# A change to a kernel

A Trainium2 kernel in raw Bass. Each change is traced through the code before it is run; then its result is given, and at the end why.

## The inputs

From the reference program:

~~~python
D_MODEL = 1024
BATCH = 1
SEQ = 256
DEPTH = 1
DEC_BATCH = 1
DEC_SEQ = 1024
PAST_LEN = 512
GRID_W = 64
D_A = D_MODEL
A_GROUPS = 4
A_CHUNK = 128
D_B = D_MODEL
POOL_WINDOWS = (2, 4, 8, 16)
B_GROUPS = len(POOL_WINDOWS)
B_GW = D_B // B_GROUPS
RET_HEADS = 4
RET_DV = D_MODEL // RET_HEADS
RET_DK = RET_DV // 2
RET_CHUNK = 128
PEER_HEADS = 8
PEER_NKEYS = 128
PEER_EXPERTS = PEER_NKEYS * PEER_NKEYS
PEER_DKEY = 256
PEER_TOPK = 16
PEER_BLOCK = 128
N_BRANCH = 3
EPS = 1e-6
IN_SPLITS = (D_A, D_A, D_B, RET_HEADS * RET_DK, RET_HEADS * RET_DK, RET_HEADS * RET_DV,
             RET_HEADS * RET_DV, RET_HEADS * RET_DV, N_BRANCH * D_MODEL)
IN_COLS = sum(IN_SPLITS)
IN_OFFSETS = tuple(int(o) for o in np.cumsum(IN_SPLITS)[:-1])
kernel_name = 'hybrid_gmlp_pool_retention_peer_flow_step'
_drawn_inputs = setup_inputs
def setup_inputs(seed: int = 0) -> dict:
    key = jax.random.key(seed)
    ks = jax.random.split(key, 21)
    f32 = jnp.float32
    nrm = lambda k, shape, s: jax.random.normal(k, shape, f32) * s
    base_logit = jnp.log(2.0 ** (5.0 + jnp.arange(RET_HEADS, dtype=f32)) - 1.0)
    return {
        'x_prompt': nrm(ks[0], (BATCH, SEQ, D_MODEL), 1.0),
        'x_sample': nrm(ks[1], (DEC_BATCH, DEC_SEQ, D_MODEL), 1.0),
        'state_ret': nrm(ks[2], (DEC_BATCH, DEPTH, 2, RET_HEADS, RET_DK, RET_DV), 1.0),
        'c': nrm(ks[3], (DEC_BATCH, D_MODEL), 1.0),
        'c_ctx': nrm(ks[4], (D_MODEL,), 1.0),
        'w_mod': nrm(ks[5], (DEPTH, D_MODEL, 6 * D_MODEL), 0.5 * D_MODEL ** -0.5),
        'b_mod': nrm(ks[6], (DEPTH, 6 * D_MODEL), 0.01),
        'norm_g': 1.0 + nrm(ks[7], (DEPTH, 2, D_MODEL), 0.02),
        'w_in': nrm(ks[8], (DEPTH, D_MODEL, IN_COLS), D_MODEL ** -0.5),
        'w_out': nrm(ks[9], (DEPTH, D_MODEL, D_MODEL), D_MODEL ** -0.5),
        'gmlp_ws': nrm(ks[10], (DEPTH, A_GROUPS, A_CHUNK, A_CHUNK), 0.5 * A_CHUNK ** -0.5),
        'gmlp_b': 1.0 + nrm(ks[11], (DEPTH, A_GROUPS, A_CHUNK), 0.02),
        'gmlp_ln_g': 1.0 + nrm(ks[12], (DEPTH, D_A), 0.02),
        'pool_w': nrm(ks[13], (DEPTH, B_GROUPS, B_GW, B_GW), B_GW ** -0.5),
        'pool_scale': 1.0 + nrm(ks[14], (DEPTH, D_B), 0.02),
        'ret_decay': base_logit[None, None, :] + nrm(ks[15], (DEPTH, 2, RET_HEADS), 0.1),
        'peer_wq': nrm(ks[16], (DEPTH, D_MODEL, PEER_HEADS * PEER_DKEY), D_MODEL ** -0.5),
        'peer_subkeys': nrm(ks[17], (DEPTH, PEER_HEADS, 2, PEER_NKEYS, PEER_DKEY // 2), (PEER_DKEY // 2) ** -0.5),
        'peer_u': nrm(ks[18], (DEPTH, PEER_EXPERTS, D_MODEL), D_MODEL ** -0.5),
        'peer_v': nrm(ks[19], (DEPTH, PEER_EXPERTS, D_MODEL), 0.5),
        'final_norm_g': 1.0 + nrm(ks[20], (D_MODEL,), 0.02),
    }
def setup_inputs(seed=0):
    import zlib
    import numpy as np
    out = dict(_drawn_inputs(seed))
    spreads = {}
    factors = {'gmlp_b': 200.0,
     'gmlp_ln_g': 200.0,
     'pool_scale': 140.678,
     'final_norm_g': 26.975,
     'state_ret': 23.272,
     'peer_wq': 5.366,
     'peer_subkeys': 5.408,
     'peer_u': 6.06,
     'peer_v': 5.387}
    for name, (base, spread) in spreads.items():
        noise = np.random.default_rng([zlib.crc32(name.encode()), seed]).standard_normal(out[name].shape)
        drawn = base * np.exp(spread * noise) if base else spread * noise
        out[name] = __import__('jax').numpy.asarray(drawn.astype(out[name].dtype))
    for name, factor in factors.items():
        out[name] = (out[name] * factor).astype(out[name].dtype)
    return out
~~~

## The kernel

This version passes the check below. Parts that the changes do not touch are left out, as marked.

~~~python
from contextlib import ExitStack
from dataclasses import dataclass
import numpy as np
import concourse.bass as bass
from concourse import mybir
ALU = mybir.AluOpType
ACT = mybir.ActivationFunctionType
AX = mybir.AxisListType
F32 = mybir.dt.float32
U32 = mybir.dt.uint32
P = 128
D = 1024
KD = D // P
CTX = 256
LAT = 1024
T = CTX + LAT
NC = T // P
CC = CTX // P
EPS = 1e-6
GRID_W = 64
WINDOWS = (2, 4, 8, 16)
G = len(WINDOWS)
GW = D // G
HEADS = 4
DK = 128
DV = 256
PH = 8
NK = 128
TOP = 16
# ... lines 30 to 35 stand in the diff
TMPS = 3
INS = 4
LHS = 8
KEEP = 6
ROWS = P
NR = NC * ROWS
ACT_LAG, PE_LAG = 1, 3
RANK_LAG = 3
LAST_PACE = 2.9
STAGES = ((0, 1), tuple(range(CC, NC)))
GROUPS = ((0, 1), (2, 3), (4, 5, 6), (7, 8, 9))
ORDER = tuple(c for cs in GROUPS for c in cs)
BASE = tuple(sum(len(cs) for cs in GROUPS[:k]) for k in range(len(GROUPS) + 1))
# ... lines 49 to 51 left out
    at = np.arange(n)
    return ((at[:, None] >= at[None, :] - a) & (at[:, None] <= at[None, :] + b)).astype(np.float64)
def pool_constants():
    rows = LAT // GRID_W
# ... lines 56 to 65 left out
def pool_sources(g, half):
    w = WINDOWS[g]
    a, b = w // 2, w - 1 - w // 2
    rows = LAT // GRID_W
    first, last = half * rows // 2 - a, (half + 1) * rows // 2 - 1 + b
    return range(max(first, 0) // 2, min(last, rows - 1) // 2 + 1)
def mirrored(G_, it, r):
    n = len(STAGES[G_])
    return it if r == 0 else n - 1 - it
# ... lines 75 to 85 stand in the diff
def gate_loads(p):
    return 1 + sum(of_latents(ORDER[n]) != of_latents(ORDER[n - 1]) for n in range(1, p + 1))
# ... lines 88 to 109 left out
class Plan:
    def __init__(self):
        self.front, self.units, self.last, self.at, self.ins = [], [], {}, {}, []
        self.tiles = self.norms = self.squares = self.gates = self.silus = 0
        self.scans = self.states = self.pools = 0
        self.ready, self.prepared, self.filler = {}, {}, iter(())
# ... lines 116 to 118 left out
    def add(self, kind, n=0, unit=None, unit_tiles=None, pe=0.0, act=0.0, dve=0.0, **kw):
        ev = Event(kind, n=n, t=self.tiles if n else -1, cost=(pe, act, dve), **kw)
        if unit is not None:
            if not self.units or self.units[-1] != unit:
                self.units.append(unit)
                ev.first = True
            ev.u = len(self.units) - 1
            self.last[ev.u] = self.tiles + (unit_tiles or n) - 1
        self.tiles += n
        self.front.append(ev)
        return ev
    def norm(self, ev):
        ev.q, self.norms = self.norms, self.norms + 1
    def square(self, ev):
        ev.s, self.squares = self.squares, self.squares + 1
    def gate(self, ev):
        ev.x, self.gates = self.gates, self.gates + 1
    def silu(self, ev):
        ev.y, self.silus = self.silus, self.silus + 1
    def takes(self, ev, what):
        ev.e = len(self.ins)
        self.ins.append(what)
    def hs(self, p):
        ev = self.add("hs", i=p, act=2.6, dve=2.6)
# ... lines 143 to 150 left out
    def fold(self, n):
        self.at["fold", n] = self.add("fold", 1, j=n, pe=1.2, dve=.2).t
    def stage(self, G_):
        cs = STAGES[G_]
# ... lines 155 to 193 left out
        for _ in self.filler:
            pass
        self.norm(self.add("on", g=G_, act=.2, dve=.4))
        step = 0
# ... lines 198 to 214 left out
    def fill(self):
        for _ in range(2):
# ... lines 217 to 219 left out
        ev = self.add("pw", n, g=G_, i=what[0], j=what[1], z=step, y=self.pools, pe=1.8 * n, dve=.7 * n)
        self.pools += n
        self.at["pw", G_, step] = ev.t + n - 1
    def group(self, k):
        cs = GROUPS[k]
# ... lines 225 to 230 left out
        ev = self.add("ln1", g=k, dve=.5)
# ... lines 232 to 295 left out
    def query(self, k, m):
        n, pairs = len(GROUPS[k]), 4 * len(GROUPS[k])
        tiles = (m < pairs) + (1 <= m <= pairs) + (2 <= m <= pairs + 1)
        ev = self.add("wq", tiles, ("wq", m // n, k) if m < pairs else None, unit_tiles=1, g=k, i=m,
                      pe=7.0 * (m < pairs) + 1.6 * (1 <= m <= pairs) + 1.0 * (m >= 2), act=1.2)
        if 2 <= m:
            self.at["rank", k, m - 2] = ev.t + tiles - 1
# ... lines 303 to 308 left out
    def ranking(self, k):
        cs = GROUPS[k]
        n, pairs = len(cs), 4 * len(cs)
        for m in range(RANK_LAG if k else 0):
            self.query(k, m)
            yield
        for m in range(pairs):
            if k and m + RANK_LAG < pairs + 2:
                self.query(k, m + RANK_LAG)
                yield
# ... lines 319 to 334 stand in the diff
            if p < 4:
                ev = self.add("mod", 1, ("wmod", p), j=p, pe=4.5, act=.6)
                self.at["mod", p] = ev.t
                if p:
                    self.fold(p - 1)
        self.fold(3)
# ... lines 341 to 351 left out
        for n, ev in enumerate(self.front):
# ... lines 353 to 355 left out
        start = {k: next(n for n, ev in enumerate(self.front) if ev.kind == "ln1" and ev.g == k)
                 for k in range(len(GROUPS))}
        for e, n in enumerate(takes):
            k = self.front[n].g
            at = start[k]
            if e >= INS:
                at = max(at, takes[e - INS])
# ... lines 363 to 369 stand in the diff
            total = sum(wall[a:b])
            rows = min(len(cs) * ROWS, total / LAST_PACE if k == len(GROUPS) - 1 else len(cs) * ROWS)
            spent = 0.0
            for n in range(a, b):
                spent += wall[n]
                due[n + 1] = BASE[k] * ROWS + rows * spent / total
        self.loaded, self.tail, self.x_at, self.gt_at, row = set(), [], 0, 0, 0
        for n, ev in enumerate(self.front):
# ... lines 378 to 387 left out
    def slot(self, R):
        return R % FEW if R < self.few else (FEW + R - self.few) % SLOTS
# ... lines 390 to 396 left out
    def row(self, R, n):
        self.events.append(Event("row", i=R))
        for ev in self.tail[:1]:
# ... lines 400 to 418 stand in the diff
        if p < NC and rows >= p * ROWS + 12:
            self.gt_at += 1
            if p == 0 or gate_loads(p) > gate_loads(p - 1):
                self.events.append(Event("ldg", p=p, c=ORDER[p]))
        p = self.x_at
        if p < NC and rows >= p * ROWS + 24:
            self.events.append(Event("ldx", p=p, c=ORDER[p]))
            self.x_at += 1
class Steps:
    def __init__(self, eng, sem):
        self.eng, self.sem, self.n = eng, sem, 0
    def step(self, ins):
        self.n += 1
        return ins.then_inc(self.sem, 1)
    def settle(self):
        if self.n:
            self.eng.wait_ge(self.sem, self.n)
    def link(self, ins):
        self.step(ins)
        self.settle()
def build(nc, a):
    plan = Plan()
    units, last, at, ins = plan.units, plan.last, plan.at, plan.ins
    with ExitStack() as ctx:
        def sb(name, shape, dt=F32):
            return ctx.enter_context(nc.sbuf_tensor(name, shape, dt))
# ... lines 445 to 466 left out
        S = view(12 * D, D, "p (r b d) -> p r b d", r=2, b=2)
# ... lines 468 to 487 left out
        inb = sb("inb", [P, INS, UW])
        junk = inb[:, 0:2, :].rearrange("p a n -> p (a n)")
# ... lines 490 to 504 stand in the diff
        cond = sb("cond", [P, KD * 2])
        sel = sb("sel", [P, 2])
# ... lines 507 to 526 left out
        mv = sb("mv", [P, 3, 2])
# ... lines 528 to 536 left out
        bp = sb("bp", [P, TOP], U32)
        ab = sb("ab", [P, 2, TOP], U32)
        abf = sb("abf", [P, 2, TOP])
        picked = sb("picked", [P, 2, TOP])
        iota16 = sb("iota16", [P, TOP])
        nmax = sb("nmax", [P, 2, 2])
# ... lines 543 to 548 stand in the diff
        hTd = nc.dram_tensor("hT_scratch", [NC, P, KD, P], F32, kind="Internal").ap()
        od = nc.dram_tensor("o_scratch", [NC, HEADS, P, 2, DV], F32, kind="Internal").ap()
        yd = nc.dram_tensor("pool_scratch", [NC, P, D], F32, kind="Internal").ap()
        x1d = nc.dram_tensor("x1_scratch", [NC, P, D], F32, kind="Internal").ap()
        h2d = nc.dram_tensor("h2_scratch", [NC, P, D], F32, kind="Internal").ap()
        m8d = nc.dram_tensor("mask_scratch", [HEADS, P, UW], F32, kind="Internal").ap()
        modd = nc.dram_tensor("mod_scratch", [8, D], F32, kind="Internal").ap()
# ... lines 556 to 562 stand in the diff
        full = [sem(f"full_{b}") for b in range(BANKS)]
        freed = [sem(f"freed_{b}") for b in range(BANKS)]
        unit_in = [sem(f"unit_in_{b}") for b in range(2)]
# ... lines 566 to 571 left out
        h2R_in = [sem(f"h2R_in_{b}") for b in range(2)]
        row_in = [sem(f"row_in_{b}") for b in range(SLOTS)]
        acc_free = [s["acc0_free"], s["acc1_free"]]
        def filled(eng, t):
            eng.wait_ge(full[t % BANKS], t // BANKS + 1)
        def emptied(eng, t):
            eng.wait_ge(freed[t % BANKS], t // BANKS + 1)
# ... lines 579 to 581 left out
            return 16 * sum(transfers(n) for n in range(u % 2, u + 1, 2))
        def before(G_, ctx_count, lat_count):
# ... lines 584 to 589 stand in the diff
        block = ctx.enter_context(nc.Block())
        @block.sync
        def _(sp):
            def load_unit(u):
# ... lines 594 to 608 left out
                else:
                    src = {"wmod": ("wmod", n), "head": ("whead", 2 * n), "head2": ("whead", 2 * n + 1),
# ... lines 611 to 621 left out
            for ev in plan.events:
# ... lines 623 to 677 left out
                elif k == "gin":
                    g = ev.g
                    cs = GROUPS[g]
# ... lines 681 to 701 left out
                elif k == "ln1":
                    g = ev.g
                    if g < 2:
                        G_ = FIRST[g]
# ... lines 706 to 724 left out
                for e in ev.loads:
# ... lines 726 to 728 left out
                    if what == "o":
                        src = od[c, n].rearrange("p r d -> p (r d)")
                    elif what == "yb":
                        src = yd[c][:, n * UW:(n + 1) * UW]
                    else:
                        src = a["x"][c][:, n * UW:(n + 1) * UW]
                    sp.dma_start(inb[:, e % INS, :], src).then_inc(in_in[e % INS], 16)
# ... lines 736 to 738 left out
        def _(pool):
# ... lines 740 to 754 left out
            st.step(g.iota(colf[:, 0:1], [[0, 1]], base=P - 1, channel_multiplier=-1,
                           allow_small_or_imprecise_dtypes=True))
            st.step(g.iota(colf[:, 1:2], [[0, 1]], base=0, channel_multiplier=1,
                           allow_small_or_imprecise_dtypes=True))
            st.step(g.iota(iota16[:, :], [[1, TOP]], base=0, channel_multiplier=0,
                           allow_small_or_imprecise_dtypes=True))
# ... lines 761 to 770 stand in the diff
            st.step(g.tensor_scalar(relf, relf, 0.0, None, ALU.max))
            st.step(g.tensor_scalar(relb, relb, 0.0, None, ALU.max))
            st.settle()
            pool.sem_inc(s["pool_consts"], 1)
            pool.wait_ge(s["exps_done"], 1)
            for h in range(HEADS):
                st.step(g.affine_select(out=m8[:, h, 0:P], in_=m8[:, h, 0:P], compare_op=ALU.is_ge,
                                        fill=0.0, base=0, pattern=[[1, P]], channel_multiplier=-1))
                st.step(g.affine_select(out=m8[:, h, P:2 * P], in_=m8[:, h, P:2 * P], compare_op=ALU.is_ge,
                                        fill=0.0, base=0, pattern=[[-1, P]], channel_multiplier=1))
# ... lines 781 to 793 stand in the diff
                    out=slot(R), out_offset=None, in_=a["peer"],
                    in_offset=bass.IndirectOffsetOnAxis(ap=idxR[:, p % KEEP, g2, col:col + 1], axis=0),
                ).then_inc(row_in[plan.slot(R)], 16)
        @block.scalar
        def _(eng):
            st = Steps(eng, s["act_step"])
            A_ = nc.scalar.activation
# ... lines 801 to 806 left out
            A_(scond[:, :, 0:2], cond.rearrange("p (k j) -> p k j", k=KD), ACT.Silu).then_inc(s["silu_done"], 1)
            eng.wait_ge(s["decay_in"], 1)
            A_(lg[:, 1, :], lg[:, 0, :], ACT.Exp, scale=-1.0).then_inc(s["lg_exp"], 1)
            eng.wait_ge(s["lg_u"], 1)
            A_(lg[:, 3, :], lg[:, 2, :], ACT.Ln).then_inc(s["lg_ln"], 1)
            eng.wait_ge(s["lg_done"], 1)
            eng.wait_ge(s["pool_consts"], 1)
            for r in range(2):
                for h in range(HEADS):
                    n = r * HEADS + h
                    col = lg[:, 5, n:n + 1]
# ... lines 818 to 822 left out
            eng.sem_inc(s["exps_done"], 1)
            def row(R):
                p, g2, pair, col, _ = row_of(R)
                n = R % LHS
                eng.wait_ge(s["gsm_done"], pair_number(p, pair) + 1)
                eng.wait_ge(s["dot_done"], R + 1)
                st.link(A_(gelus[:, n:n + 1], dots[:, n:n + 1], ACT.Gelu_apprx_tanh))
                st.link(A_(wgts[:, n:n + 1], gelus[:, n:n + 1], ACT.Copy,
                           scale=gsmR[:, p % KEEP, g2, col:col + 1]))
                if R >= LHS:
                    eng.wait_ge(s["row_free"], R - LHS + 1)
                A_(lhs[:, n, :], fold[:, :], ACT.Copy, scale=wgts[:, n:n + 1]).then_inc(s["w_done"], 1)
            def exps(z):
                b = z % 2
                eng.wait_ge(s["top_done"], 2 * z + 2)
# ... lines 838 to 840 left out
                last_exp.then_inc(s["exp_done"], 1)
            def root(q, n):
                eng.wait_ge(s["ms_done"], q + 1)
                A_(stds[:, q % 4, 0:n], mss[:, q % 4, 0:n], ACT.Sqrt).then_inc(s["std_done"], 1)
            for ev in plan.events:
                k, t = ev.kind, ev.t
                if k == "row":
                    if 0 <= ev.i - ACT_LAG < NR:
# ... lines 849 to 867 stand in the diff
                    if ev.p:
                        eng.wait_ge(s["y_out"], 16 * ev.p)
                    eng.dma_start(yb[:, :], x1d[ev.c]).then_inc(s["yx_in"], 16)
                elif k == "fa":
                    eng.wait_ge(s["y_sum"], ev.p + 1)
                    st.link(A_(ps[:, 1, :], yb[:, 0:UW], ACT.Square, accum_out=ysq[:, 0:1]))
                    A_(ps[:, 1, :], yb[:, UW:D], ACT.Square, accum_out=ysq[:, 1:2]).then_inc(s["y_sq"], 1)
                elif k == "fb":
                    eng.wait_ge(s["y_ms"], ev.p + 1)
                    A_(ysq[:, 4:5], ysq[:, 3:4], ACT.Sqrt).then_inc(s["y_std"], 1)
                elif k == "fc":
                    eng.wait_ge(s["y_done"], ev.p + 1)
                    eng.dma_start(a["y"][ev.c], yb[:, :]).then_inc(s["y_out"], 16)
# ... lines 881 to 888 left out
                elif k == "ht":
                    G_ = int(ev.i > 0)
# ... lines 891 to 905 left out
                elif k in ("hq", "hk"):
# ... lines 907 to 918 left out
                    A_(dst[:, ev.j * w:(ev.j + 1) * w], bank(t)[:, 0:w], ACT.Copy,
                       scale=1.0 if k == "hq" else float(DK ** -0.5)).then_inc(freed[t % BANKS], 1)
# ... lines 921 to 924 left out
                elif k == "sA":
# ... lines 926 to 934 left out
                    for r in range(2):
                        e = A_(kd[:, ev.i % 2, r, :], bank(t)[:, r * P:(r + 1) * P], ACT.Copy,
                               scale=kdec[:, r * HEADS + ev.h:r * HEADS + ev.h + 1])
# ... lines 938 to 955 left out
                elif k == "on":
                    eng.wait_ge(s["ms_done"], ev.q + 1)
                    here = slice(STAGES[ev.g][0], STAGES[ev.g][-1] + 1)
# ... lines 959 to 990 left out
                elif k == "rg":
# ... lines 992 to 994 left out
                    A_(tmp[:, ev.x % TMPS, :], bank(t), ACT.Tanh, scale=0.5).then_inc(s["gate_done"], 1)
                elif k == "tr":
                    filled(eng, t)
                    A_(mT[:, ev.j * UW:(ev.j + 1) * UW], bank(t), ACT.Copy).then_inc(freed[t % BANKS], 1)
                elif k == "h2a":
                    eng.wait_ge(s["in_free"], at["wo", ev.g, 1, len(GROUPS[ev.g]) - 1] + 1)
                    eng.wait_ge(s["sq_done"], ev.s)
                    A_(junk, X1[:, ev.i, :], ACT.Square, accum_out=sqs[:, ev.s % 4, 0:1]).then_inc(s["sq_done"], 1)
                elif k == "h2b":
                    root(ev.q, 1)
                elif k == "h2c":
                    for b in range(2):
                        filled(eng, t + b)
                        A_(h2T[:, ev.i, 4 * b:4 * b + 4, :], bank(t + b).rearrange("p (k n) -> p k n", k=4),
                           ACT.Copy).then_inc(freed[(t + b) % BANKS], 1)
                elif k == "wq":
                    m, pairs = ev.i, 4 * len(GROUPS[ev.g])
                    if m < pairs:
                        filled(eng, t)
                        A_(qp[:, m % 2, :], bank(t), ACT.Copy).then_inc(freed[t % BANKS], 1)
                    if 1 <= m <= pairs:
                        t1 = t + (m < pairs)
                        filled(eng, t1)
                        A_(qpT[:, (m - 1) % 2, :], bank(t1), ACT.Copy).then_inc(freed[t1 % BANKS], 1)
                    if ev.g == 0 and m >= 2:
                        t2 = at["rank", 0, m - 2]
                        filled(eng, t2)
# ... lines 1022 to 1027 stand in the diff
        def _(pe):
            mm, transpose = nc.tensor.matmul, nc.tensor.transpose
            def room(t):
                if t >= BANKS:
                    pe.wait_ge(freed[t % BANKS], t // BANKS)
            def group(out, pairs):
                for n, (lhsT, rhs) in enumerate(pairs):
                    done = mm(out, lhsT, rhs, start=n == 0, stop=n == len(pairs) - 1)
# ... lines 1036 to 1049 stand in the diff
            for ev in plan.events:
                k, t = ev.kind, ev.t
                if k == "row":
# ... lines 1053 to 1058 left out
                if k == "mod":
# ... lines 1060 to 1064 left out
                    done.then_inc(full[t % BANKS], 1)
                elif k == "late":
                    room(t)
                    w2 = ring[:, ev.u % 2, :].rearrange("p (m k n) -> p m k n", m=2, k=KD)
                    for m in range(2):
                        for kk in (0, 2, 4, 6, 1, 3, 5, 7):
# ... lines 1071 to 1076 stand in the diff
                    emptied(pe, at["mod", ev.j])
                    for b in range(4):
                        done = mm(bank(t)[:, 2 * b:2 * b + 2], modrow[:, ev.j % 2, b * P:(b + 1) * P], sel[:, :],
                                  start=True, stop=True)
                    done.then_inc(full[t % BANKS], 1)
                elif k == "pack":
                    room(t)
                    pe.wait_ge(s["pk_done"], 1)
                    transpose(bank(t)[0:HALF, 0:P], pk.rearrange("p j v b -> p (j v b)"),
                              ident[:, :]).then_inc(full[t % BANKS], 1)
                elif k == "ht":
# ... lines 1088 to 1093 left out
                    done.then_inc(full[t % BANKS], 1)
                elif k in ("hq", "hk"):
                    room(t)
                    n = min(UW, width[ev.g])
                    if ev.g:
                        pe.wait_ge(s["hl_in"], 16 * (NC - CC))
# ... lines 1100 to 1102 left out
                    group(bank(t)[:, 0:n], [(w[:, kk, c0:c0 + P], hT[ev.g][:, kk, ev.j * n:(ev.j + 1) * n])
                                            for kk in range(KD)]).then_inc(full[t % BANKS], 1)
# ... lines 1105 to 1112 left out
                elif k == "sA":
                    cs = [mirrored(ev.g, ev.i, r) for r in range(2)]
# ... lines 1115 to 1123 left out
                    for r in range(2):
                        here = slice(cs[r] * P, (cs[r] + 1) * P)
# ... lines 1126 to 1128 left out
                elif k == "sB":
                    cs = [mirrored(ev.g, ev.i, r) for r in range(2)]
# ... lines 1131 to 1171 left out
                elif k == "pw":
# ... lines 1173 to 1175 left out
                    for n in range(ev.n):
                        room(t + n)
                        for c2 in range(2):
                            pairs = []
                            for b in range(2):
                                if ev.g:
                                    src = tmp[:, (2 * ev.z + b) % TMPS, (2 * n + c2) * P:(2 * n + c2 + 1) * P]
# ... lines 1183 to 1201 left out
                elif k == "mix":
                    pe.wait_ge(s["zv_done"], ev.p + 1)
                    for j in range(2):
                        room(t + j)
                        for b in range(2):
                            g2 = 2 * j + b
# ... lines 1208 to 1236 left out
                elif k == "wq":
# ... lines 1238 to 1256 left out
                    if 2 <= m <= 4 * n + 1:
                        pair = (m - 2) // n
# ... lines 1259 to 1266 left out
        def _(dve):
            st = Steps(dve, s["dve_step"])
# ... lines 1269 to 1272 left out
            dve.sem_inc(s["decay_in"], 1)
            dve.wait_ge(s["lg_exp"], 1)
            st.link(v.tensor_scalar(lg[:, 2, :], lg[:, 1, :], 1.0, None, ALU.add))
            dve.sem_inc(s["lg_u"], 1)
# ... lines 1277 to 1284 left out
            dve.sem_inc(s["lg_done"], 1)
            def mod_columns(t, first_block):
                filled(dve, t)
                v.tensor_tensor(mod[:, first_block:first_block + 4, :],
                                bank(t)[:, 0:8].rearrange("p (b j) -> p b j", b=4),
                                bmod[:, first_block:first_block + 4].unsqueeze(2).to_broadcast([P, 4, 2]),
                                ALU.add).then_inc(freed[t % BANKS], 1)
            def mean_squares(q, n):
                v.tensor_scalar(mss[:, q % 4, 0:n], sqs[:, q_square[q] % 4, 0:n], 1.0 / D, EPS, ALU.mult,
                                ALU.add).then_inc(s["ms_done"], 1)
            q_square = {ev.q: ev.s for ev in plan.front if ev.q >= 0 and ev.s >= 0}
            def inverse_roots(q, n):
                dve.wait_ge(s["std_done"], q + 1)
# ... lines 1298 to 1309 stand in the diff
                st.link(v.max(out_v[:, 0:8], values))
                st.step(v.max_index(out_i[:, 0:8], out_v[:, 0:8], values))
                st.link(v.match_replace(spare, out_v[:, 0:8], values, LOWEST))
                st.link(v.max(out_v[:, 8:16], spare))
                st.link(v.max_index(out_i[:, 8:16], out_v[:, 8:16], spare))
            def rank_sides(ev):
# ... lines 1316 to 1323 left out
                if ev.g and ev.j:
                    dve.sem_inc(freed[ev.y % BANKS], 1)
            def rank_sums(ev):
                b, hd = ev.z % 2, ev.j
# ... lines 1328 to 1332 left out
                v.tensor_scalar(nmax[:, b, hd:hd + 1], best[:, 0:1], -1.0, None, ALU.mult
                                ).then_inc(s["top_done"], 1)
            def experts(ev):
# ... lines 1336 to 1338 left out
                st.link(v.tensor_copy(abf[:, :, :], ab[:, :, :]))
                st.link(v.tensor_tensor(hot[:, :, :, :],
                                        abf[:, :, :].unsqueeze(3).to_broadcast([P, 2, TOP, TOP]),
                                        iota16[:, :].unsqueeze(1).unsqueeze(1).to_broadcast([P, 2, TOP, TOP]),
                                        ALU.is_equal))
# ... lines 1344 to 1373 stand in the diff
                    if ev.i < NR:
                        row(ev.i)
# ... lines 1376 to 1392 stand in the diff
                    dve.sem_inc(s["acc1_free"], 1)
                    st.link(v.tensor_tensor(ysq[:, 2:3], ysq[:, 0:1], ysq[:, 1:2], ALU.add))
                    v.tensor_scalar(ysq[:, 3:4], ysq[:, 2:3], 1.0 / D, EPS, ALU.mult,
                                    ALU.add).then_inc(s["y_ms"], 1)
                elif k == "fb":
                    dve.wait_ge(s["y_std"], ev.p + 1)
                    st.link(v.reciprocal(ysq[:, 5:6], ysq[:, 4:5]))
                    v.scalar_tensor_tensor(out=yb[:, :], in0=yb[:, :], scalar=ysq[:, 5:6], in1=fg[:, :],
                                           op0=ALU.mult, op1=ALU.mult).then_inc(s["y_done"], 1)
                elif k == "hs":
# ... lines 1403 to 1405 left out
                    for c in range(2):
                        here = xin[ev.i][:, c, :]
                        done = v.tensor_scalar(here, here, rsts[:, ev.q % 4, c:c + 1], None, ALU.mult)
                    done.then_inc(s["x_done"], 1)
                elif k == "fold":
                    mod_columns(t, 4 * ev.j)
                    if ev.j == 3:
                        emptied(dve, t)
                        v.scalar_tensor_tensor(out=s1[:, :, :], in0=mod[:, 8:16, :], scalar=1.0,
                                               in1=ng[:, 0:8].unsqueeze(2).to_broadcast([P, KD, 2]),
                                               op0=ALU.add, op1=ALU.mult).then_inc(s["mod_done"], 1)
# ... lines 1417 to 1472 left out
                elif k == "on":
                    here = slice(STAGES[ev.g][0], STAGES[ev.g][-1] + 1)
# ... lines 1475 to 1479 left out
                elif k == "pw":
# ... lines 1481 to 1484 left out
                    scale = psc[:, ev.i * GW:(ev.i + 1) * GW].unsqueeze(1).to_broadcast([P, 2, GW])
# ... lines 1486 to 1518 left out
                elif k == "mix":
                    dve.wait_ge(s["tmp_free"], at["ga", ev.g, 1, ev.i] + 1)
                    for j in range(2):
                        filled(dve, t + j)
                        for b in range(2):
                            g2 = 2 * j + b
# ... lines 1525 to 1532 left out
                elif k == "rg":
# ... lines 1534 to 1539 left out
                    for r in range(2):
                        part = slice(r * DV, (r + 1) * DV)
# ... lines 1542 to 1558 left out
                elif k == "gb":
# ... lines 1560 to 1562 left out
                    v.scalar_tensor_tensor(out=gate, in0=gate, scalar=1.0, in1=inb[:, ev.e % INS, :],
                                           op0=ALU.add, op1=ALU.mult).then_inc(s["in_free"], 1)
# ... lines 1565 to 1567 left out
                elif k == "wo":
                    dst = X1[:, ev.i, ev.j * UW:(ev.j + 1) * UW]
                    filled(dve, t)
                    dve.wait_ge(s["gm_in"], 48 * (ev.g + 1))
                    v.tensor_tensor(dst, bank(t), gmod[:, 0, ev.j * UW:(ev.j + 1) * UW], ALU.mult
                                    ).then_inc(freed[t % BANKS], 1)
# ... lines 1574 to 1580 left out
                elif k == "h2b":
# ... lines 1582 to 1589 left out
                    v.tensor_tensor(h, h, gmod[:, 2, :], ALU.add).then_inc(s["h2_done"], 1)
                elif k == "topa":
                    rank_sides(ev)
                elif k == "topb":
                    rank_sums(ev)
# ... lines 1595 to 1604 stand in the diff
def columns_of(x):
    x = x.reshape(-1, x.shape[-1] // P, P)
# ... lines 1607 to 1623 left out
        at = gm0 + 2 * D + h * DV
# ... lines 1625 to 1671 left out
~~~

## The check

Each version is built for the chip and then run in the instruction-level simulator with its race detector on. The run must end, and the outputs must be finite and agree with the reference within bounds. A version can fail by a data race, a semaphore race, a deadlock, NaN or inf, wrong values, a read of memory that it has not written, or a refusal by the build. The simulator fills memory that was never written with NaN and refuses most reads of bytes that still belong to an earlier tile.

## Change 1, to the kernel above

~~~diff
--- before.py
+++ after.py
@@ -30,6 +30,8 @@
 UW = 512
 LOWEST = -3.0e38
 HALF = P // 2
+QT = P // 4
+PICKS = TOP // 4
 SLOTS = 8
 FEW = 6
 BANKS = 6
@@ -75,11 +77,13 @@
 def of_latents(c):
     return int(c >= CC)
 def row_of(R):
-    p, rr = divmod(R, ROWS)
-    pair, g, qq = rr // 32, rr // 16 % 2, rr % 16
-    return p, g, pair, pair * 16 + qq, 2 * pair + qq // 8
+    p, n = divmod(R, ROWS)
+    g, pair = 2 * (n // HALF) + n // 8 % 2, n // 16 % 4
+    return p, g, pair, 8 * pair + n % 8, 2 * pair + n // PICKS % 2
 def last_row(p, g):
-    return p * ROWS + 96 + 16 * g + 15
+    return p * ROWS + HALF * (g // 2) + 48 + 8 * (g % 2) + 7
+def h2_load(p, g):
+    return 2 * p + g // 2 + 1
 def pair_number(p, pair):
     k = next(k for k in range(len(GROUPS)) if p < BASE[k + 1])
     return 4 * BASE[k] + pair * len(GROUPS[k]) + p - BASE[k]
@@ -319,16 +323,29 @@
             pair, i = divmod(m, n)
             for hd in range(2):
                 for part in "abc":
-                    ev = self.add("top" + part, g=k, i=m, h=2 * pair + hd, j=hd, c=cs[i], p=BASE[k] + i,
-                                  z=4 * BASE[k] + m, y=self.at["rank", k, m],
-                                  act=.8 * (hd == 0 and part == "c"), dve=3.3)
-                    if part == "c" and hd == 0 and m:
-                        before, ib = divmod(m - 1, n)
-                        ev.ready = (BASE[k] + ib, before)
+                    self.add("top" + part, g=k, i=m, h=2 * pair + hd, j=hd, c=cs[i], p=BASE[k] + i,
+                             z=4 * BASE[k] + m, y=self.at["rank", k, m],
+                             act=.8 * (hd == 0 and part == "c"), dve=2.8)
                     yield
-        ev = self.add("gsm", g=k, z=4 * BASE[k] + pairs - 1, act=.8, dve=2.0)
-        ev.ready = (BASE[k] + n - 1, 3)
+                    if m and hd == 0 and part == "c":
+                        self.moved(k, m - 1)
+                        yield
+                    if m and hd == 1 and part == "a":
+                        self.laid(k, m - 1)
+                        yield
+        self.add("gsm", g=k, z=4 * BASE[k] + pairs - 1, act=.8, dve=1.0)
+        self.moved(k, pairs - 1)
+        self.laid(k, pairs - 1)
         yield
+    def moved(self, k, m):
+        pair, i = divmod(m, len(GROUPS[k]))
+        z = 4 * BASE[k] + m
+        self.at["mv", z] = self.add("mv", 1, g=k, p=BASE[k] + i, j=pair, z=z, pe=1.6, act=.3).t
+    def laid(self, k, m):
+        pair, i = divmod(m, len(GROUPS[k]))
+        z = 4 * BASE[k] + m
+        ev = self.add("mw", g=k, p=BASE[k] + i, j=pair, z=z, y=self.at["mv", z], dve=.3)
+        ev.ready = (BASE[k] + i, pair)
     def make_front(self):
         for p in (0, 1, 2, 3, 4):
             self.hs(p)
@@ -363,7 +380,7 @@
             self.front[at].loads += (e,)
     def merge(self):
         wall = [max(ev.cost) for ev in self.front]
-        starts = [self.ready[BASE[k], int(len(cs) > 2)] for k, cs in enumerate(GROUPS)] + [len(self.front)]
+        starts = [self.ready[BASE[k], 2 * (len(cs) > 2)] for k, cs in enumerate(GROUPS)] + [len(self.front)]
         due = [0.0] * (len(self.front) + 1)
         for k, cs in enumerate(GROUPS):
             a, b = starts[k], starts[k + 1]
@@ -400,19 +417,22 @@
             self.events.append(ev)
         self.tail = self.tail[1:]
         p = (R - PE_LAG) // ROWS
-        for g in range(2):
+        for g in range(4):
             if R >= PE_LAG and R - PE_LAG == last_row(p, g):
                 self.events.append(Event("ev", p=p, c=ORDER[p], j=g))
-                if g:
+                if g == 3:
                     self.tail = [Event(kind, p=p, c=ORDER[p]) for kind in ("fa", "fb", "fc")]
         if R == NR + PE_LAG - 1:
             self.events += self.tail
         self.spare(R + 1, n)
+    @staticmethod
+    def quarter_before(p, g):
+        return (p, g - 2) if g >= 2 else (p - 1, g + 2)
     def spare(self, rows, n):
         for p in range(NC):
-            for g in range(2):
+            for g in range(4):
                 if (p, g) not in self.loaded and self.prepared[p] <= n and (
-                        p == 0 or rows >= last_row(p - 1, g) + 2):
+                        h2_load(p, g) == 1 or rows >= last_row(*self.quarter_before(p, g)) + 2):
                     self.loaded.add((p, g))
                     self.events.append(Event("ldh", p=p, c=ORDER[p], j=g))
         p = self.gt_at
@@ -490,15 +510,15 @@
         psc = inb[:, 2:4, :].rearrange("p a n -> p (a n)")
         H2 = [lng, tmp[:, 0:2, :].rearrange("p a n -> p (a n)")]
         ident = sb("ident", [P, P])
-        fold = sb("fold", [P, HALF])
-        lhs = sb("lhs", [P, LHS, HALF])
+        fold = sb("fold", [P, QT])
+        lhs = sb("lhs", [P, LHS, QT])
         h2R = sb("h2R", [P, 2, D])
         fg = sb("fg", [P, D])
         yb = sb("yb", [P, D])
-        gt2 = sb("gt2", [P, UW])
+        gt2 = sb("gt2", [P, GW])
         mix = sb("mix", [P, G * P])
-        idxR = sb("idxR", [P, KEEP, 2, HALF], U32)
-        gsmR = sb("gsmR", [P, KEEP, 2, HALF])
+        idxR = sb("idxR", [P, KEEP, 4, QT], U32)
+        gsmR = sb("gsmR", [P, KEEP, 4, QT])
         dots = sb("dots", [P, LHS])
         gelus = sb("gelus", [P, LHS])
         wgts = sb("wgts", [P, LHS])
@@ -543,6 +563,7 @@
         es = sb("es", [P, 2, 2, TOP])
         esum = sb("esum", [P, 2, 2])
         rsum = sb("rsum", [P, 2])
+        vals = sb("vals", [P, 2, 4, 2, 2, PICKS])
         ps = ctx.enter_context(nc.psum_tensor("ps", [P, 8, 512], F32))
         def bank(t):
             return ps[:, 2 + t % BANKS, :]
@@ -556,7 +577,7 @@
         names = """const_in silu_done pool_consts decay_in lg_exp lg_u lg_ln lg_done exps_done mask_done
             m8_out m8_in mod_done pk_done modd_out lng_in subk_in psc_in pw_in hT_out hg_in state_in state_out
             sm_done state_done zero_done zv_done sq_done ms_done std_done x_done tmp_free gate_done in_free
-            h2_done gm_in hl_in cond_done top_done exp_done gsm_done idx_done dot_done w_done row_free
+            h2_done gm_in hl_in cond_done top_done exp_done gsm_done val_done idx_done dot_done w_done row_free
             acc0_free acc1_free gt2_in yx_in y_sum y_sq y_ms y_std y_done y_out
             act_step dve_step pool_step""".split()
         s = {n: sem(n) for n in names}
@@ -584,6 +605,10 @@
             return 0 if G_ == FIRST[0] else (ctx_count, lat_count)[FIRST[0]]
         def scans_by(G_, h=HEADS):
             return before(G_, HEADS * CC, HEADS * (NC - CC)) + len(STAGES[G_]) * h
+        def sums(g):
+            return ps[:, g // 2, g % 2 * GW:(g % 2 + 1) * GW]
+        def moved(t):
+            return bank(t)[:, 0:4 * 4 * PICKS].rearrange("p (g v n) -> p g v n", g=4, v=2)
         def slot(R):
             return slots[:, plan.slot(R), :]
         last_rank = at["rank", 0, 4 * len(GROUPS[0]) - 1]
@@ -761,10 +786,9 @@
             st.settle()
             st.step(g.affine_select(out=ident[:, :], in_=ident[:, :], compare_op=ALU.not_equal, fill=1.0,
                                     base=0, pattern=[[-1, P]], channel_multiplier=1))
-            st.link(g.affine_select(out=fold[:, :], in_=fold[:, :], compare_op=ALU.not_equal, fill=1.0,
-                                    base=0, pattern=[[-1, HALF]], channel_multiplier=1))
-            st.step(g.affine_select(out=fold[:, :], in_=fold[:, :], compare_op=ALU.not_equal, fill=1.0,
-                                    base=-HALF, pattern=[[-1, HALF]], channel_multiplier=1))
+            for b in range(4):
+                st.link(g.affine_select(out=fold[:, :], in_=fold[:, :], compare_op=ALU.not_equal, fill=1.0,
+                                        base=-QT * b, pattern=[[-1, QT]], channel_multiplier=1))
             for b in range(4):
                 st.link(g.affine_select(out=sel[:, :], in_=sel[:, :], compare_op=ALU.not_equal, fill=1.0,
                                         base=-32 * b, pattern=[[-1, 2]], channel_multiplier=1))
@@ -781,13 +805,13 @@
             st.settle()
             pool.sem_inc(s["mask_done"], 1)
             for R in range(NR):
-                p, g2, pair, col, head = row_of(R)
+                p, g2, pair, col, _ = row_of(R)
                 if R == 0:
                     pool.wait_ge(s["m8_out"], 16)
                     pool.wait_ge(s["hT_out"], 16 * (NC - CC))
                 if R == plan.few:
-                    pool.wait_ge(s["idx_done"], 8 * BASE[1])
-                pool.wait_ge(s["idx_done"], 2 * pair_number(p, pair) + head % 2 + 1)
+                    pool.wait_ge(s["idx_done"], 4 * BASE[1])
+                pool.wait_ge(s["idx_done"], pair_number(p, pair) + 1)
                 if plan.displaced(R) >= 0:
                     pool.wait_ge(s["row_free"], plan.displaced(R) + 1)
                 g.indirect_dma_start(
@@ -849,19 +873,19 @@
                         row(ev.i - ACT_LAG)
                 elif k == "ldh":
                     eng.wait_ge(h2_out[ev.c], 16)
-                    if ev.p:
-                        eng.wait_ge(s["dot_done"], last_row(ev.p - 1, ev.j) + 1)
-                    for i in range(2):
-                        eng.dma_start(h2R[i * HALF:(i + 1) * HALF, ev.j, :],
-                                      h2d[ev.c][ev.j * HALF:(ev.j + 1) * HALF, :]).then_inc(h2R_in[ev.j], 16)
+                    if h2_load(ev.p, ev.j) > 1:
+                        eng.wait_ge(s["dot_done"], last_row(*plan.quarter_before(ev.p, ev.j)) + 1)
+                    for i in range(4):
+                        eng.dma_start(h2R[i * QT:(i + 1) * QT, ev.j % 2, :],
+                                      h2d[ev.c][ev.j * QT:(ev.j + 1) * QT, :]).then_inc(h2R_in[ev.j % 2], 16)
                 elif k == "ldg":
                     eng.wait_ge(s["modd_out"], 16)
                     if ev.p:
                         eng.wait_ge(s["y_done"], ev.p)
                     v = 4 * of_latents(ev.c) + 3
-                    for i in range(2):
-                        src = modd[v:v + 1, i * UW:(i + 1) * UW]
-                        eng.dma_start(gt2[i * HALF:(i + 1) * HALF, :], src.to_broadcast([HALF, UW])
+                    for i in range(4):
+                        src = modd[v:v + 1, i * GW:(i + 1) * GW]
+                        eng.dma_start(gt2[i * QT:(i + 1) * QT, :], src.to_broadcast([QT, GW])
                                       ).then_inc(s["gt2_in"], 16)
                 elif k == "ldx":
                     eng.wait_ge(x1_out[ev.c], 16)
@@ -1022,6 +1046,12 @@
                         A_(score[:, m - 2, :], bank(t2), ACT.Copy).then_inc(freed[t2 % BANKS], 1)
                 elif k == "topc" and ev.j == 0 and ev.i:
                     exps(ev.z - 1)
+                elif k == "mv":
+                    filled(eng, t)
+                    if ev.p >= KEEP:
+                        eng.wait_ge(s["w_done"], (ev.p - KEEP + 1) * ROWS)
+                    A_(gsmR[:, ev.p % KEEP, :, 8 * ev.j:8 * ev.j + 8], moved(t)[:, :, 1, :],
+                       ACT.Copy).then_inc(s["gsm_done"], 1)
                 elif k == "gsm":
                     exps(ev.z)
         @block.tensor
@@ -1036,14 +1066,14 @@
                 return done
             def row(R):
                 p, g2, _, _, _ = row_of(R)
-                n = R % ROWS
-                start, stop = n == 16 * g2, n == 96 + 16 * g2 + 15
+                n = R % HALF
+                start, stop = n == 8 * (g2 % 2), n == 48 + 8 * (g2 % 2) + 7
                 pe.wait_ge(s["w_done"], R + 1)
                 if start and p:
-                    pe.wait_ge(acc_free[g2], p)
-                for j in range(2):
-                    done = mm(ps[j * HALF:(j + 1) * HALF, g2, :], lhs[:, R % LHS, :],
-                              slot(R)[:, D + j * UW:D + (j + 1) * UW], start=start, stop=stop)
+                    pe.wait_ge(acc_free[g2 // 2], p)
+                for j in range(4):
+                    done = mm(sums(g2)[j * QT:(j + 1) * QT, :], lhs[:, R % LHS, :],
+                              slot(R)[:, D + j * GW:D + (j + 1) * GW], start=start, stop=stop)
                 done.then_inc(s["row_free"], 1)
             pe.wait_ge(s["silu_done"], 1)
             pe.wait_ge(s["pool_consts"], 1)
@@ -1071,6 +1101,16 @@
                             b = kk // 2
                             done = mm(bank(t)[32 * b:32 * b + 32, m * DV:(m + 1) * DV], scond[:, kk, :], w2[:, m, kk, :],
                                       start=kk % 2 == 0, stop=kk % 2 == 1)
+                    done.then_inc(full[t % BANKS], 1)
+                elif k == "mv":
+                    room(t)
+                    pe.wait_ge(s["val_done"], ev.z + 1)
+                    for g2 in range(4):
+                        for i in range(4):
+                            done = mm(bank(t)[i * QT:(i + 1) * QT, 4 * g2 * PICKS:4 * (g2 + 1) * PICKS],
+                                      ident[:, g2 * QT:(g2 + 1) * QT],
+                                      vals[:, ev.z % 2, i, :, :, :].rearrange("p v h s -> p (v h s)"),
+                                      start=True, stop=True)
                     done.then_inc(full[t % BANKS], 1)
                 elif k == "fold":
                     room(t)
@@ -1298,12 +1338,12 @@
                 st.link(v.reciprocal(rsts[:, q % 4, 0:n], stds[:, q % 4, 0:n]))
             def row(R):
                 p, g2, _, _, _ = row_of(R)
-                dve.wait_ge(h2R_in[g2], 32 * (p + 1))
+                dve.wait_ge(h2R_in[g2 % 2], 64 * h2_load(p, g2))
                 dve.wait_ge(row_in[plan.slot(R)], 16 * plan.use(R))
                 if R >= LHS:
                     dve.wait_ge(s["w_done"], R - LHS + 1)
                 u = slot(R)[:, 0:D]
-                v.tensor_tensor_reduce(out=u, in0=u, in1=h2R[:, g2, :], scale=1.0, scalar=0.0,
+                v.tensor_tensor_reduce(out=u, in0=u, in1=h2R[:, g2 % 2, :], scale=1.0, scalar=0.0,
                                        op0=ALU.mult, op1=ALU.add,
                                        accum_out=dots[:, R % LHS:R % LHS + 1]).then_inc(s["dot_done"], 1)
             def top16(values, spare, out_v, out_i):
@@ -1344,30 +1384,22 @@
                 st.link(v.tensor_tensor(hot[:, :, :, :], hot[:, :, :, :],
                                         tf[:, :, :].unsqueeze(2).to_broadcast([P, 2, TOP, TOP]), ALU.mult))
                 st.link(v.tensor_reduce(picked[:, :, :], hot[:, :, :, :], AX.X, ALU.add))
-                if p >= KEEP:
-                    dve.wait_ge(s["w_done"], (p - KEEP + 1) * ROWS)
-                for g2 in range(2):
-                    for i in range(2):
-                        here = picked[g2 * HALF:(g2 + 1) * HALF, :, :].rearrange("p v (q i) -> p v i q", i=2)
-                        done = v.scalar_tensor_tensor(
-                            out=idxR[i * HALF:(i + 1) * HALF, p % KEEP, g2, ev.h * 8:ev.h * 8 + 8],
-                            in0=here[:, 0, i, :], scalar=float(NK), in1=here[:, 1, i, :],
-                            op0=ALU.mult, op1=ALU.add)
-                done.then_inc(s["idx_done"], 1)
-                dve.wait_ge(s["idx_done"], 2 * ev.z + ev.j + 1)
-            def softmax(z, p, pair):
+                if ev.z >= 2:
+                    filled(dve, at["mv", ev.z - 2])
+                here = picked.rearrange("p v (i s) -> p v i s", i=4)
+                st.step(v.scalar_tensor_tensor(out=vals[:, ev.z % 2, :, 0, ev.j, :], in0=here[:, 0, :, :],
+                                               scalar=float(NK), in1=here[:, 1, :, :],
+                                               op0=ALU.mult, op1=ALU.add))
+            def softmax(z):
                 b = z % 2
                 dve.wait_ge(s["exp_done"], z + 1)
                 st.link(v.reciprocal(rsum[:, :], esum[:, b, :]))
                 for hd in range(2):
-                    for g2 in range(2):
-                        for i in range(2):
-                            there, h = slice(g2 * HALF, (g2 + 1) * HALF), 2 * pair + hd
-                            done = v.tensor_scalar(
-                                gsmR[i * HALF:(i + 1) * HALF, p % KEEP, g2, h * 8:h * 8 + 8],
-                                es[there, b, hd, :].rearrange("p (q i) -> p i q", i=2)[:, i, :],
-                                rsum[there, hd:hd + 1], None, ALU.mult)
-                done.then_inc(s["gsm_done"], 1)
+                    st.step(v.tensor_scalar(vals[:, b, :, 1, hd, :],
+                                            es[:, b, hd, :].rearrange("p (i s) -> p i s", i=4),
+                                            rsum[:, hd:hd + 1], None, ALU.mult))
+                st.settle()
+                dve.sem_inc(s["val_done"], 1)
             for ev in plan.events:
                 k, t = ev.kind, ev.t
                 if k == "row":
@@ -1376,17 +1408,17 @@
                 elif k == "ev":
                     p, g2 = ev.p, ev.j
                     dve.wait_ge(s["row_free"], last_row(p, g2) + 1)
-                    dve.wait_ge(s["gt2_in"], 32 * gate_loads(p))
+                    dve.wait_ge(s["gt2_in"], 64 * gate_loads(p))
                     dve.wait_ge(s["yx_in"], 16 * (p + 1))
-                    st.link(v.tensor_tensor(ps[:, g2, :], ps[:, g2, :], gt2[:, :], ALU.mult))
-                    here = slice(g2 * HALF, (g2 + 1) * HALF)
-                    for j in range(2):
-                        part = yb[here, j * UW:(j + 1) * UW]
-                        st.step(v.tensor_tensor(part, part, ps[j * HALF:(j + 1) * HALF, g2, :], ALU.add))
+                    st.link(v.tensor_tensor(sums(g2), sums(g2), gt2[:, :], ALU.mult))
+                    here = slice(g2 * QT, (g2 + 1) * QT)
+                    for j in range(4):
+                        part = yb[here, j * GW:(j + 1) * GW]
+                        st.step(v.tensor_tensor(part, part, sums(g2)[j * QT:(j + 1) * QT, :], ALU.add))
                     st.settle()
-                    if g2 == 0:
+                    if g2 == 1:
                         dve.sem_inc(s["acc0_free"], 1)
-                    else:
+                    elif g2 == 3:
                         dve.sem_inc(s["y_sum"], 1)
                 elif k == "fa":
                     dve.wait_ge(s["y_sq"], ev.p + 1)
@@ -1595,10 +1627,17 @@
                 elif k == "topc":
                     experts(ev)
                     if ev.j == 0 and ev.i:
-                        pair, i = divmod(ev.i - 1, len(GROUPS[ev.g]))
-                        softmax(ev.z - 1, BASE[ev.g] + i, pair)
+                        softmax(ev.z - 1)
+                elif k == "mw":
+                    filled(dve, ev.y)
+                    if ev.p >= KEEP:
+                        dve.wait_ge(s["w_done"], (ev.p - KEEP + 1) * ROWS)
+                    st.link(v.tensor_copy(idxR[:, ev.p % KEEP, :, 8 * ev.j:8 * ev.j + 8], moved(ev.y)[:, :, 0, :]))
+                    dve.sem_inc(s["idx_done"], 1)
+                    dve.wait_ge(s["gsm_done"], ev.z + 1)
+                    dve.sem_inc(freed[ev.y % BANKS], 1)
                 elif k == "gsm":
-                    softmax(ev.z, BASE[ev.g + 1] - 1, 3)
+                    softmax(ev.z)
 def units_of(w):
     n = w.shape[1] // UW
     return np.ascontiguousarray(w.reshape(KD, P, n, UW).transpose(2, 1, 0, 3)).reshape(n, P, KD * UW)
~~~

### Trace

1. The diff, hunk by hunk.
- Constants: `QT` = 32, `PICKS` = 4.
- `row_of`, `last_row`, `h2_load`: a tile's 128 rows now cover four token quarters.
- `ranking`, `moved`, `laid`: new events `mv` (one rotating bank) and `mw`.
- `starts`, `row`, `quarter_before`, `spare`: four `ev` and four `ldh` events per tile.
- Buffers: `fold`, `lhs`, `gt2` shrink; `idxR`, `gsmR` are reshaped; `vals` is new, 2·4·2·2·4·4 = 512 bytes per partition.
- Semaphore `val_done`; helpers `sums` (PSUM banks 0 and 1, two 256-column halves each) and `moved`.
- Pool: four selects on `fold`, new `idx_done` counts.
- ACT: `ldh`, `ldg`, `mv`. PE: `row`, `mv`. DVE: dots, `experts`, `softmax`, `ev`, `mw`.

2. Row numbering. `g, pair = 2 * (n // HALF) + n // 8 % 2, n // 16 % 4`. For p=0: n=0..7 gives g=0, pair 0, col 0..7; n=8..15 gives g=1, pair 0; n=16..23 gives g=0, pair 1; n=48..55 gives g=0, pair 3; n=56..63 gives g=1, pair 3; n=64 begins g=2; n=120..127 gives g=3. `last_row(0, g)` is 55, 63, 119, 127, matching those ends. Each (g, col) is met once.

3. Does the matmul gather place the picks where the row reads them? Output partitions `i*QT:(i+1)*QT` receive tokens `g2*QT:(g2+1)*QT` from the `ident` columns, with the 16 values of `vals[:, z%2, i]` ordered v, h, s. `moved(t)` splits 64 columns into g=4, v=2, n=8, so n = 4h+s, written to `8*j : 8*j+8`. The row's `col = 8*pair + n%8` selects that. Each partition i·32+t holds pick 4i+s of token t. `fold` has ones at p = 32b + column, so the weighted fold adds the four picks of a token. The layout is right.

4. Is a `vals` half reused too early? `experts` at z≥2 runs `filled(dve, at["mv", ev.z - 2])` before writing half z%2, and the full increment sits on the last of the 16 `mv` matmuls. `softmax(z)` follows both `experts` calls of z, settles all DVE steps and then does `dve.sem_inc(s["val_done"], 1)`. PE waits `val_done >= z+1`. Both heads and both v values are written before `mv`. This closes. At z=2 the event `mv` 0 was already placed after the first topc of m=1, so the wait is not on something later in the plan.

5. `mv`'s bank is read by ACT (v=1) and DVE (v=0). DVE does `st.link` on its copy, waits `gsm_done >= z+1` and only then frees the bank, so PE cannot refill it early. Are the two reads themselves ordered? No: both wait on `full`, and neither waits on the other's read. The Trainium skill's PSUM page says that ScalarE and VectorE reading the same bank and quadrant together collide, different columns included. So a possible collision stands here, dependent on timing.

6. `h2R` loads. `ldh` issues four DMAs of 16, 64 per load, into `h2R_in[j % 2]`; `row` waits `64 * h2_load(p, g2)`: 64 for p=0 g=0/1, 128 for g=2/3, 192 for p=1 g=0. A later load waits `dot_done` past `quarter_before`: (0,2) waits row 55 done, (1,0) waits row 119 done. Only one load per half is in flight. `gt2_in` likewise counts four DMAs per load, 64. Both close.

7. Index readiness. Pool waits `idx_done >= pair_number(p, pair) + 1`, and `mw` raises it once per pair in the order of z. `plan.few` waits `4 * BASE[1]`, the pair count of group 0. `gsmR` is written by ACT with an increment on the copy, and the row function waits `gsm_done >= pair_number + 1`. Both counts close. The `w_done` guard for p≥6 is now on ACT as well as DVE; the merge lines that place `mv` relative to the rows are left out in part, so a hang there cannot be excluded on these lines alone, but nothing printed shows one.

8. Accumulation. `sums(g)` is `ps[:, g // 2, g % 2 * GW:(g % 2 + 1) * GW]`: g=0 is bank 0 columns 0..255, g=1 is bank 0 columns 256..511. PE has `start, stop = n == 8 * (g2 % 2), n == 48 + 8 * (g2 % 2) + 7` with n = R % 64. Trips for p=0:
- n=0, g=0, start: four matmuls, one per quadrant j, clear bank 0's bits and write columns 0..255.
- n=1..7, g=0: add.
- n=8, g=1, start true while g=0 is still open until n=55.
- n=16, g=0, start false.

Can the second start harm the first group, given that the columns are disjoint? The skill's PSUM page states that a `first_mm` matmul clears the written bits of the whole 2 KiB bank on each quadrant it touches. The four matmuls of n=8 touch all four quadrants of bank 0, so the bits of columns 0..255 are cleared too. At n=16 the matmul for g=0 finds clear bits and overwrites. The sum of n=0..7 is lost. From n=17 on it accumulates again. Group g=1 loses nothing, because no start follows n=8 in that bank until the next tile.

9. Does the old arrangement explain why this was safe before? The removed code put g=0 in `ps[..., 0, :]` and g=1 in `ps[..., 1, :]`, so the two open groups had separate banks. The new code has two open groups per bank, repeated for g=2/g=3 at n=64+8 in bank 1. The semaphore `acc_free[g2 // 2]` orders only tile p against p-1 and does not keep either start away.

10. Size of the loss. n=0..7 is pair 0, eight columns times four partition blocks, 32 picks: heads 0 and 1 of 8, all 16 picks each. So tokens in quarters 0 and 2 of every tile lose two of eight heads' expert output. `peer_v` is drawn with 0.5 × 5.387 and the result feeds `yb` before the final norm. The omission is finite and large, in half of all tokens.

11. Evacuation. `ev` for j=0 waits `row_free >= last_row + 1` = 56, then DVE reads and writes bank 0 columns 0..255. Rows 56..63 still write columns 256..511 of bank 0 on all quadrants. Does anything hold PE? It waits only `w_done >= R+1`; dots 56..58 precede this `ev` on DVE, so PE may run rows 56..58 meanwhile. The bytes are disjoint, but the bank and quadrants are the same: an unordered engine pair on one bank, the same between j=2 and rows 120..122. A checker that works by bank could report this.

12. Legality of the rest. `mv` outputs start at partitions 0, 32, 64, 96 and 16 columns each, all from one bank. `ev` adds have one PSUM input and one SBUF input. `moved(...)` copies into U32 and F32 are PSUM reads. No refusal is visible.

13. Weighing. On a chip the lost partial sum of step 8 is certain on every schedule, since it follows from PE program order alone. The bank sharing of steps 11 and 5 depends on timing and touches disjoint bytes or only reads. The forecast is a run that ends with finite but wrong outputs in quarters 0 and 2 of each tile, with a reported bank conflict from step 11 as the second possibility.

Verdict before the run: it gives wrong values (chance of passing: 3 in 100).

### Result

The version failed with a data race.

~~~text
PsumBankConflict: PSUM bank conflict (core 0): DVE READ(ps) and the earlier Activation READ(ps) both use PSUM bank 6, partitions 0-31, and nothing orders them: the earlier instruction is Activation instruction #239 and engine DVE is only synchronized with Activation instructions through #238.
Prior Instruction I-7751 : ACT Activation wait:S[full_4]>=28 out=[dt.float32@gsmR_set:[[768, 128], [32, 4], [1, 8]]] in=[dt.float32@ps_set+3080:[[4096, 128], [16, 4], [1, 8]], 0, 1, 0] func=ActivationFunctionType.Copy  update:S[gsm_done]++1
Current Instruction I-32850 : DVE TensorCopy wait:S[full_4]>=28 out=[dt.uint32@idxR_set:[[768, 128], [32, 4], [1, 8]]] in=[dt.float32@ps_set+3072:[[4096, 128], [16, 4], [1, 8]]]  update:S[dve_step]++1
~~~

## Trying a fix

Step 5: ACT #239 and DVE's `mw` copy both read PSUM bank 6 after only `full_4 >= 28`; `gsm_done` is awaited too late, so move that wait forward. Step 11 is the same slip in `ev`; step 8's second start needs mending as well.

~~~diff
--- before.py
+++ after.py
@@ -419,5 +419,5 @@
         p = (R - PE_LAG) // ROWS
         for g in range(4):
-            if R >= PE_LAG and R - PE_LAG == last_row(p, g):
+            if R >= PE_LAG and R - PE_LAG == last_row(p, g | 1):
                 self.events.append(Event("ev", p=p, c=ORDER[p], j=g))
                 if g == 3:
@@ -1068,5 +1068,5 @@
                 p, g2, _, _, _ = row_of(R)
                 n = R % HALF
-                start, stop = n == 8 * (g2 % 2), n == 48 + 8 * (g2 % 2) + 7
+                start, stop = n == 0, n == HALF - 1
                 pe.wait_ge(s["w_done"], R + 1)
                 if start and p:
@@ -1408,5 +1408,5 @@
                 elif k == "ev":
                     p, g2 = ev.p, ev.j
-                    dve.wait_ge(s["row_free"], last_row(p, g2) + 1)
+                    dve.wait_ge(s["row_free"], last_row(p, g2 | 1) + 1)
                     dve.wait_ge(s["gt2_in"], 64 * gate_loads(p))
                     dve.wait_ge(s["yx_in"], 16 * (p + 1))
@@ -1633,7 +1633,7 @@
                     if ev.p >= KEEP:
                         dve.wait_ge(s["w_done"], (ev.p - KEEP + 1) * ROWS)
+                    dve.wait_ge(s["gsm_done"], ev.z + 1)
                     st.link(v.tensor_copy(idxR[:, ev.p % KEEP, :, 8 * ev.j:8 * ev.j + 8], moved(ev.y)[:, :, 0, :]))
                     dve.sem_inc(s["idx_done"], 1)
-                    dve.wait_ge(s["gsm_done"], ev.z + 1)
                     dve.sem_inc(freed[ev.y % BANKS], 1)
                 elif k == "gsm":
~~~

DVE now reads the moved bank after ACT. Both `ev` of a bank come after its 64 rows, placed behind row 63 or 127 plus `PE_LAG`, so their wait cannot block the dots it needs. One start per bank leaves the odd quarter's bits clear, so its first row overwrites. No space is added. The left-out merge lines, and a fault that the early stop hid, remain the risk; a pass is likely. Chance of passing: 77 in 100.

The patched version passed the check.

The patched version passed, so the run bears out the moved `gsm_done` wait; it was not run on a chip. It does not prove the hunks for steps 8 and 11 one by one. The patch cures the fault. It gives up overlap: the two reads of the moved bank, and an even quarter's evacuation beside the odd quarter's last eight rows. `filled(dve, ev.y)` in `mw` is now redundant.

## Why change 1 failed

The rule that decides the case is in the message and on the Trainium skill's PSUM page: two engines on one bank and quadrant conflict, reads against reads and different columns included. Before the change DVE alone wrote `idxR` and `gsmR`, from `picked` and `es` in SBUF, so no such pair of readers existed there.

A chip would be harmed if the reads overlapped: the page measures `PSUM_COLLISION` and mostly wrong data for colliding readers (not run for this kernel).

The trace in hindsight. Step 5 found the pair and the rule, but closed with "a possible collision stands here, dependent on timing". Step 13 then discounted it as "only reads", although the cited page includes read against read. The pair has no wait between its two reads, and the race detector reports missing order, so for this check it was certain.

It also comes first. Pool waits `idx_done >= pair_number(p, pair) + 1` before fetching a row, and only `mw` raises `idx_done`, after its copy. So the first unordered copy precedes every row matmul on which steps 8 and 11 rest. Step 13's forecast of finite wrong values was therefore false, and the bank conflict that it held as a second possibility was step 11's; the run reported step 5's.

The lost partial sum of step 8 follows from the page's `first_mm` rule and PE order, but no run shows it. The patched version does not have it: one start per bank clears the bits, and the odd quarter's first row overwrites. Nor does it have step 11's pair, since both `ev` of a bank wait for all 64 of its rows.

To carry over. When a change lets two engines use the same PSUM bank and 32-partition quadrant, reads included, look for an order that starts the later access only after the earlier one has completed. A wait that only delays the freeing of the bank does not give that order. Rank such a pair by where it first runs.
